# A change to a kernel

A Trainium2 kernel in raw Bass. Each change is traced through the code before it is run; then its result is given, and at the end why.

## The inputs

From the reference program:

~~~python
D_MODEL = 1024
BATCH = 1
SEQ = 512
DEPTH = 2
GRID_W = 64
CTX_LEN = 256
N_Q_HEADS = 8
N_KV_HEADS = 2
GROUP = N_Q_HEADS // N_KV_HEADS
HEAD_DIM = 64
ATTN_WIDTH = N_Q_HEADS * HEAD_DIM
KV_WIDTH = N_KV_HEADS * HEAD_DIM
CONV_WIDTH = D_MODEL - ATTN_WIDTH
IN_WIDTH = ATTN_WIDTH + 2 * KV_WIDTH + 2 * CONV_WIDTH
CONV_KERNEL = 31
CONV_PAD = CONV_KERNEL // 2
WINDOW = 128
BLOCK_Q = 128
SPAN = BLOCK_Q + 2 * WINDOW
D_FF = -(-8 * D_MODEL // (3 * 256)) * 256
ROPE_BASE = 10000.0
ROPE_HALF = HEAD_DIM // 2
ROPE_FREQS = HEAD_DIM // 4
EPS = 1e-6
NEG_INF = -1e30
SCALE = HEAD_DIM ** -0.5
kernel_name = "hybrid_swa_conformer_dit"
_drawn_inputs = setup_inputs
def setup_inputs(seed: int = 0) -> dict:
    key = jax.random.key(seed)
    ks = jax.random.split(key, 20)
    f32 = jnp.float32
    nrm = lambda k, shape, s: jax.random.normal(k, shape, f32) * s
    return {
        "x": nrm(ks[0], (BATCH, SEQ, D_MODEL), 1.0),
        "c": nrm(ks[1], (BATCH, D_MODEL), 1.0),
        "ctx": nrm(ks[2], (BATCH, CTX_LEN, D_MODEL), 1.0),
        "c_ctx": nrm(ks[3], (D_MODEL,), 1.0),
        "w_ada": nrm(ks[4], (DEPTH, D_MODEL, 6 * D_MODEL), D_MODEL ** -0.5),
        "b_ada": nrm(ks[5], (DEPTH, 6 * D_MODEL), 0.02),
        "g_mix": 1.0 + nrm(ks[6], (DEPTH, D_MODEL), 0.05),
        "w_in": nrm(ks[7], (DEPTH, D_MODEL, IN_WIDTH), D_MODEL ** -0.5),
        "attn_sink": nrm(ks[8], (DEPTH, N_Q_HEADS), 1.0),
        "w_dw": nrm(ks[9], (DEPTH, CONV_KERNEL, CONV_WIDTH), CONV_KERNEL ** -0.5),
        "b_dw": nrm(ks[10], (DEPTH, CONV_WIDTH), 0.02),
        "ln_g": 1.0 + nrm(ks[11], (DEPTH, CONV_WIDTH), 0.05),
        "ln_b": nrm(ks[12], (DEPTH, CONV_WIDTH), 0.02),
        "g_attn_out": 1.0 + nrm(ks[13], (DEPTH, ATTN_WIDTH), 0.05),
        "g_conv_out": 1.0 + nrm(ks[14], (DEPTH, CONV_WIDTH), 0.05),
        "w_out": nrm(ks[15], (DEPTH, D_MODEL, D_MODEL), D_MODEL ** -0.5),
        "g_ffn": 1.0 + nrm(ks[16], (DEPTH, D_MODEL), 0.05),
        "w_gate_up": nrm(ks[17], (DEPTH, D_MODEL, 2 * D_FF), D_MODEL ** -0.5),
        "w_down": nrm(ks[18], (DEPTH, D_FF, D_MODEL), D_FF ** -0.5),
        "g_final": 1.0 + nrm(ks[19], (D_MODEL,), 0.05),
    }
def setup_inputs(seed=0):
    import zlib
    import numpy as np
    out = dict(_drawn_inputs(seed))
    spreads = {}
    factors = {'attn_sink': 8.0, 'b_dw': 3.931, 'ln_b': 5.275}
    for name, (base, spread) in spreads.items():
        noise = np.random.default_rng([zlib.crc32(name.encode()), seed]).standard_normal(out[name].shape)
        drawn = base * np.exp(spread * noise) if base else spread * noise
        out[name] = __import__('jax').numpy.asarray(drawn.astype(out[name].dtype))
    for name, factor in factors.items():
        out[name] = (out[name] * factor).astype(out[name].dtype)
    return out
~~~

## The kernel

This version passes the check below. Parts that the changes do not touch are left out, as marked.

~~~python
import math
from contextlib import ExitStack
import numpy as np
import concourse.bass as bass
from concourse import mybir
F32, F32R, BF16 = mybir.dt.float32, mybir.dt.float32r, mybir.dt.bfloat16
ALU, ACT, AX = mybir.AluOpType, mybir.ActivationFunctionType, mybir.AxisListType
P = 128
D = 1024
DT = D // P
DEPTH = 2
N, L = 512, 256
T = N + L
TB, NB, LB = T // P, N // P, L // P
HEADS, KV, HD = 8, 2, 64
# ... lines 16 to 18 left out
CT = CW // P
# ... lines 20 to 22 left out
HW = HC + L + 2
# ... lines 24 to 28 left out
SCALE = HD ** -0.5
# ... lines 30 to 51 left out
FIRST, USES = {}, {}
# ... lines 53 to 74 left out
class Chain:
    def __init__(self, engine, sem):
        self.engine, self.sem, self.n = engine, sem, 0
    def link(self, instruction):
        instruction.then_inc(self.sem, 1)
        self.n += 1
        self.engine.wait_ge(self.sem, self.n)
def hybrid_backbone(nc, xT, params, w_ada, w_conv, w_mix, w_out, w_gu, w_dn0, w_dn1, w_dn2,
                    rope, ident_in, masks_in, out):
    with ExitStack() as ctx:
        def sb(name, shape, dt=F32):
            return ctx.enter_context(nc.sbuf_tensor(name, shape, dt))
        def sem(name):
            return ctx.enter_context(nc.semaphore(name))
# ... lines 89 to 102 left out
        tmp = [sb(f"tmp{j}", [P, T]) for j in range(2)]
        act_out = sb("act_out", [P, T])
        rs = sb("inv_root", [P, T])
        shifted = sb("shift_product", [P, 2, 2])
        shifted_rot = sb("shift_product_rotated", [P, 2])
# ... lines 108 to 115 left out
        cosT = sb("cosT", [P, N])
        sinT = sb("sinT", [P, N])
# ... lines 118 to 132 left out
        with ExitStack() as h_scope:
            hH = h_scope.enter_context(nc.sbuf_tensor("h_high", [P, DT, HW], F32R))
            hL = h_scope.enter_context(nc.sbuf_tensor("h_low", [P, DT, HW], F32R))
            with ExitStack() as s:
                z = s.enter_context(nc.sbuf_tensor("z_padded", [P, CT, ZW], F32))
                cv = s.enter_context(nc.sbuf_tensor("conv", [P, CT, T], F32))
                K2 = s.enter_context(nc.sbuf_tensor("k_stacked", [P, KV, 2, T], F32R))
                Q2 = s.enter_context(nc.sbuf_tensor("q_stacked", [P, HEADS, T], F32R))
            with ExitStack() as s:
                conv_high = s.enter_context(nc.sbuf_tensor("conv_high", [P, CT, ZW], F32R))
                conv_low = s.enter_context(nc.sbuf_tensor("conv_low", [P, CT, T], F32R))
                s.enter_context(nc.sbuf_tensor("gap_k_stacked", [P, KV * 2 * T], F32))
                attn_high = s.enter_context(nc.sbuf_tensor("attn_high", [P, CT, T], F32R))
                attn_low = s.enter_context(nc.sbuf_tensor("attn_low", [P, CT, T], F32R))
            with ExitStack() as s:
                s.enter_context(nc.sbuf_tensor("gap_z_conv", [P, CT * (ZW + T)], F32))
                s.enter_context(nc.sbuf_tensor("gap_k", [P, KV * 2 * T + HEADS * T - 2 * SH * RW], F32))
# ... lines 150 to 152 left out
            with ExitStack() as s:
                s.enter_context(nc.sbuf_tensor("gap_conv", [P, CT * (ZW + T)], F32))
                ada_in_u = s.enter_context(nc.sbuf_tensor("ada_in_u", [P, AGW], F32))
            with ExitStack() as s:
                s.enter_context(nc.sbuf_tensor("gap_ff", [P, 2 * max(CHUNKS) * T + 16], F32))
                ada_in_ff = s.enter_context(nc.sbuf_tensor("ada_in_ff", [P, AGW], F32))
            with ExitStack() as s:
                s.enter_context(nc.sbuf_tensor("gap_line", [P, 8], F32))
# ... lines 161 to 168 left out
        with ExitStack() as s:
            prob = s.enter_context(nc.sbuf_tensor("prob", [P, 3, 5 * P], F32))
            V = s.enter_context(nc.sbuf_tensor("v_tokens", [P, TB, KV * HD], F32))
            s.enter_context(nc.sbuf_tensor("gap", [P, CT * HW - 5 * P * 3 - TB * KV * HD], F32))
            aT = s.enter_context(nc.sbuf_tensor("attn_out", [P, CT, T], F32))
            s.enter_context(nc.sbuf_tensor("gap2", [P, CT * (HW - T)], F32))
            PT = s.enter_context(nc.sbuf_tensor("probT", [P, 2, 5, GRP, P], F32))
        bank = ctx.enter_context(nc.psum_tensor("banks", [P, 8, 512], F32))
# ... lines 177 to 192 left out
        slot_free = [sem(f"slot_read_out{j}") for j in range(2)]
# ... lines 194 to 196 left out
        ada_tr, ada_cols = sem("ada_rows_transposed"), sem("ada_columns_ready")
# ... lines 198 to 205 left out
        r_ok, qk_high, q_ok = sem("rope_done"), sem("qk_high_ready"), sem("q_ready")
# ... lines 207 to 213 left out
        ln_d, ln_y, ln_s = sem("conv_centred"), sem("conv_scaled"), sem("conv_silu_done")
        conv_sum, conv_hi, conv_lo = sem("conv_sum_ready"), sem("conv_high_ready"), sem("conv_low_ready")
# ... lines 216 to 219 left out
        dve_self, pool_self = sem("dve_self"), sem("pool_self")
        def col(name, i, layer=0):
            o = (layer * LAYER_COLS if name not in ("g_final", "cond") else 0) + OFF[name] + i
            return par[:, o:o + 1]
# ... lines 224 to 227 left out
        def mod_cols(context):
            return [(0, 0, N), (1, HC, HW)] if context else [(0, 0, N // 2), (1, N // 2, HC)]
# ... lines 230 to 259 left out
        ADA_IN = {(0, "u"): 1, (0, "qkv"): 2, (0, "gu0"): 3, (0, "gu1"): 4, (0, "dn1"): 5}
        ON_PE = ("u", "qkv")
        SUM_IN, TURN_IN = {(0, "dn0"): 3, (0, "dn1"): 4, (0, "gu2"): 5}, {(0, "qkv"): 1}
# ... lines 263 to 272 left out
        V_TILE, LAST_Q = 4, 5
        ROPE_INDEX = {0: 0, 1: 1, 2: 2, 3: 3, LAST_Q: 4}
# ... lines 275 to 288 left out
        def _(sp):
# ... lines 290 to 308 left out
            sp.dma_start(cosT[:], rope[0]).then_inc(rope_in, 16)
            sp.dma_start(sinT[:], rope[1]).then_inc(rope_in, 16)
# ... lines 311 to 341 left out
        def _(pe):
# ... lines 343 to 358 left out
            def ada_turn(g):
                pe.wait_ge(ada_rowed, g + 1)
                for j in range(4):
                    last = nc.tensor.transpose(bank[:, SMALL, P * j:P * j + P], ada_row[g][:, P * j:P * j + P], ident[:])
                last.then_inc(ada_tr, 1)
# ... lines 364 to 368 left out
            def stat_tokens(key, blocks):
                sum_ready(key)
                width = mean_col[:, 0:1] if key[1] in ("n1", "n2") else mean_col[:, 1:2]
                for b in range(blocks):
                    last = mm(bank[:, SMALL, b:b + 1], ssum[:, P * b:P * b + P], width, start=True, stop=True)
                last.then_inc(tok_mm, 1)
            def stat_broadcast(key, blocks):
                if key[1] == "mean":
                    sum_ready(key)
                    pe.wait_ge(conv_ok, (CT - 1) * (key[0] + 1))
                    lat, con = ssum[:, 0:N], ssum[:, N:T]
                else:
                    pe.wait_ge(diag_ok, root_index[key] + 1)
                    if key[1] == "cn":
                        pe.wait_ge(a_ok, group_index[key[0], len(queries(key[0])) - 1] + 1)
                    if key[1] == "an":
                        pe.wait_ge(rs_ok, rs_index[key[0], "cn"] + 1)
                    place = sq[0] if key[1] == "var" else scratch
                    lat, con = place[:, 0:N], place[:, N:T]
                last = mm(bank[:, BC, 0:N], ones[:], lat, start=True, stop=True)
                if blocks > NB:
                    last = mm(bank[:, BC + 1, 0:L], ones[:], con, start=True, stop=True)
                last.then_inc(bc_ok, 1)
# ... lines 392 to 405 left out
            def gemm_block(layer, name, i, j, ktiles, rhsH, rhsL, cols, ready=None, after=()):
                pe.wait_ge(w_low, i * 2 + (2 * FIRST[layer, name] + j + 1))
                if not isinstance(i, int) or USES[layer, name] + i > 0:
                    pe.wait_ge(slot_free[j], i + USES[layer, name])
                tile_product(j, 0, j, ktiles, rhsH, rhsL, 0, cols, ready, after)
            def conv_tile(layer, k):
                j = k % 2
                turn = 2 * layer + k // 2 if j else layer
                pe.wait_ge(wd_in[j], 16 * (turn + 1))
                pe.wait_ge(zr_in[j], 16 * SH * SH * (turn + 1))
# ... lines 416 to 426 left out
            def last_gu(c):
# ... lines 428 to 430 left out
                for i in range(plain):
                    for j in range(2):
                        after = [(7, lambda: stat_tokens(key, NB))] if i + j == 0 else \
                            [(2, lambda: stat_broadcast(key, NB))] if i == 0 else ()
                        gemm_block(layer, name, i, j, DT, hH, hL, mod_cols(False),
                                   (h_ok, h_index[key]) if i + j == 0 else None, after)
                for j in range(2):
                    gemm_block(layer, name, plain, j, DT, hn_high, hn_low, [(0, 0, N)],
                               (hn_ok, 0) if plain and j == 0 else None)
                with pe.Fori(plain + 1, PAIRS_OF[name]) as i:
                    for j in range(2):
                        gemm_block(layer, name, i, j, DT, hn_high, hn_low, [(0, 0, N)])
            def phase(layer, name, ktiles, rhsH, rhsL, cols, ready=None, key=None, blocks=TB):
                pairs = PAIRS_OF[name]
                with_ada = (layer, name) in ADA_IN and name in ON_PE
                after = {0: [], 1: []}
                if (layer, name) in SUM_IN:
                    g = SUM_IN[layer, name]
                    after[1].append((1, lambda: ada_sum(g)))
                    after[1].append((DT - 2, lambda: ada_turn(g)))
                if name == "u" and key is not None:
                    after[1] += [(0, lambda: stat_tokens(key, blocks)), (6, lambda: stat_broadcast(key, blocks))]
                elif key is not None:
                    after[0].append((5 if blocks == TB else 7, lambda: stat_tokens(key, blocks)))
                    after[1].append((0 if blocks == TB else 2, lambda: stat_broadcast(key, blocks)))
                if (layer, name) in TURN_IN:
                    after[name == "u"].append((3, lambda: ada_turn(TURN_IN[layer, name])))
                loop = not with_ada and name != "u"
                for i in range(1 if loop else pairs):
                    for j in range(2):
                        gemm_block(layer, name, i, j, ktiles, rhsH, rhsL, cols, ready if i + j == 0 else None,
                                   after[j] if i == 0 else ())
# ... lines 463 to 467 left out
                if loop:
                    with pe.Fori(1, pairs) as i:
                        for j in range(2):
                            gemm_block(layer, name, i, j, ktiles, rhsH, rhsL, cols)
            def out_phase(layer, name, blocks):
                high, low = (conv_high, conv_low) if name == "ob" else (attn_high, attn_low)
                for t in range(DT):
# ... lines 475 to 477 left out
                    if t >= 2 or name == "oa":
                        pe.wait_ge(slot_free[m], USES[layer, name] + t // 2)
                    if name == "ob" and t == 0:
                        pe.wait_ge(conv_lo, CT * (layer + 1))
                    tile_product(j, 4 * m, m, CT, high, low, 0, tok_cols(blocks == TB, False),
                                 (h_ok, h_index[layer, "an"]) if name == "oa" and t == 0 else None)
                    if name == "ob" and t == 0:
                        stat_broadcast((layer, "cn"), blocks)
                    if name == "ob" and t == 2:
# ... lines 487 to 492 stand in the diff
                unit0 = GRP * group_index[layer, 0]
                def scores(n):
                    q, i = order[n]
                    g, b, keys = qs[q]
                    u = unit0 + n
                    if n == 0:
                        pe.wait_ge(k_ok, layer + 1)
                        pe.wait_ge(q_ok, CT * layer + 2)
                        pe.wait_ge(conv_ok, (CT - 1) * (layer + 1))
                    if n < 2:
                        pe.wait_ge(slot_free[n], USES[layer, "ob"])
                    if i == 0 and q == len(qs) // 2:
                        pe.wait_ge(q_ok, CT * (layer + 1))
# ... lines 506 to 508 left out
                    parts, at = [], first
                    for tiles in KEY_TILES[b]:
                        parts += [(at, P * len(tiles), Q2[:, g * GRP + i, P * b:P * b + P],
                                   key_columns(K2[:, g, part, :], tiles)) for part in range(2)]
                        at += P * len(tiles)
                    if b < NB:
                        place, m0, m1 = MASK_AT[b][0], *MASK_AT[b][1:]
                        parts.append((first + P * place, P * (m1 - m0), identb[:],
                                      maskb[:, m0:m1, :].rearrange("p m t -> p (m t)")))
                    in_bank = [at // 512 for at, *_ in parts]
                    for m, (at, w, lhs, rhs) in enumerate(parts):
# ... lines 520 to 522 left out
                def turn(n):
# ... lines 524 to 533 left out
                def values(q, m):
                    g, b, keys = qs[q]
                    n = group_index[layer, q]
                    if m == 0:
                        pe.wait_ge(pt_ok, GRP * (n + 1))
                        if q == 0:
                            pe.wait_ge(rs_ok, rs_index[layer, "var"] + 1)
# ... lines 541 to 549 left out
                gemm_block(layer, "qkv", 2, 1, DT, hH, hL, mod_cols(blocks == TB),
                           after=[(4, lambda: scores(0))])
                if turn_last:
                    ada_turn(ADA_IN[layer, "qkv"])
# ... lines 554 to 556 left out
                pe.wait_ge(ada_cols, AG * (layer + 1))
                for b in range(TB):
                    last = nc.tensor.transpose(wide[:, 512 * PTB + P * b:512 * PTB + P * b + P],
                                               tmp[0][:, P * b:P * b + P], ident[:])
                last.then_inc(v_tr, 1)
                scores(3)
                for n in range(len(order)):
                    turn(n)
# ... lines 565 to 578 left out
            for k in range(DT):
                ada_unit((0, k))
                if k == 2:
                    stat_tokens((0, "n1"), TB)
                elif k == 4:
                    stat_broadcast((0, "n1"), TB)
# ... lines 585 to 587 left out
            ada_turn(0)
            keep_busy(9)
            for layer in range(DEPTH):
                context = layer == 0
                blocks = TB if context else NB
                pe.wait_ge(sh_ok, 2 * layer + 1)
                phase(layer, "u", DT, hH, hL, mod_cols(context), (h_ok, h_index[layer, "n1"]),
                      (layer, "n1") if layer else None, TB)
                for i in range(PAIRS_OF["qkv"]):
# ... lines 597 to 614 stand in the diff
                out_phase(layer, "oa", blocks)
                pe.wait_ge(sh_ok, 2 * layer + 2)
                for c, tiles in enumerate(CHUNKS):
                    if layer:
                        last_gu(c)
                    else:
                        phase(layer, f"gu{c}", DT, hH, hL, mod_cols(context), (h_ok, h_index[layer, "n2"]) if c == 0 else None,
# ... lines 622 to 624 left out
            stat_tokens((DEPTH, "n1"), NB)
            stat_broadcast((DEPTH, "n1"), NB)
        @block.scalar
        def _(act):
            f = nc.scalar.activation
            def split_high(layer, name, i, j):
                step = 4 if name in ("oa", "ob") else 2
                done = 2 * USES[layer, name] + (2 * j + 2 if step == 4 else j + 1)
                act.wait_ge(gemm, i * step + done)
                act.wait_ge(raw_in[j], i * 16 + 16 * (FIRST[layer, name] + 2))
                k = ktiles_after(layer, name, i)
                f(wH[j][:, 0:k, :], raw[j][:, 0:k, :], ACT.Copy).then_inc(w_high, 1)
# ... lines 637 to 645 left out
            def root(key, blocks):
                act.wait_ge(tok_mm, root_index[key] + 1)
                f(per_tok[:, 0, 0:blocks], bank[:, SMALL, 0:blocks], ACT.Sqrt, bias=eps[:]).then_inc(tok_root, 1)
            def copy_root(key, width):
                act.wait_ge(bc_ok, stat_index[key] + 1)
                to = sq[1] if key[1] == "var" else rs
                f(to[:, 0:width], wide[:, 512 * BC:512 * BC + width], ACT.Copy).then_inc(rs_ok, 1)
            def high(k, src, scales):
                for a, b, scale in scales:
                    last = f(hH[:, k, hcols(a, b)], src[:, a:b], ACT.Copy, scale=scale)
                last.then_inc(high_ok, 1)
            def shift_high(layer, shift):
                for at in (N, HW - 2):
                    last = f(hH[:, :, at:at + 2], mod[:, layer, shift * DT:(shift + 1) * DT, :], ACT.Copy)
# ... lines 660 to 665 left out
            def ada_after(layer, name):
                if (layer, name) in ADA_IN and name in ON_PE:
                    ada_rows(ADA_IN[layer, name])
            def conv_copy(layer, k, width):
                act.wait_ge(conv_mm, (CT - 1) * layer + k)
                f(cv[:, k, 0:width], wide[:, 512 * BC:512 * BC + width], ACT.Identity, bias=col("b_dw", k, layer))\
                    .then_inc(conv_ok, 1)
            def q_high(layer, t, width):
                head, j = 2 * (ROPE_INDEX[t] - 1), t % 2
                act.wait_ge(r_ok, 5 * layer + ROPE_INDEX[t] + 1)
                f(Q2[0:HD, head, 0:width], tmp[j][0:HD, 0:width], ACT.Copy)
                f(Q2[HD:P, head + 1, 0:width], tmp[j][HD:P, 0:width], ACT.Copy).then_inc(qk_high, 1)
# ... lines 678 to 691 stand in the diff
                order = [(q, i) for q in range(len(qs)) for i in range(GRP)]
                unit0 = GRP * group_index[layer, 0]
                def exponential(n):
                    u, (q, i) = unit0 + n, order[n]
                    w, c = P * len(qs[q][2]), u % 4
# ... lines 697 to 699 left out
                    f(probs[u % 4][:, 0:w], score_place(u, qs[q][2]), ACT.Exp,
                      bias=nmax[:, c:c + 1], scale=SCALE, accum_out=psums[:, c:c + 1])
                    f(esink[:, c:c + 1], col("sink", qs[q][0] * GRP + i, layer), ACT.Exp,
                      bias=nmax[:, c:c + 1]).then_inc(exp_ok, 1)
# ... lines 704 to 725 left out
            f(cond[:, :, 0:2], par[:, OFF["cond"]:OFF["cond"] + 2 * DT].rearrange("p (k v) -> p k v", v=2),
              ACT.Silu).then_inc(cond_ok, 1)
# ... lines 728 to 735 left out
            root((0, "n1"), TB)
# ... lines 737 to 739 left out
            act.wait_ge(ada_cols, 1)
            shift_high(0, 0)
            for k in range(DT):
                high(k, x[:, k, :], gains(0, 0, True, k))
            first_high(1)
            for layer in range(DEPTH):
# ... lines 746 to 755 stand in the diff
                    act.wait_ge(slot_free[1], USES[layer, "u"] + i + 1)
                    if CT * layer + i:
                        act.wait_ge(z_ok, CT * layer + i)
                    for a, b, v in streams(context):
                        last = f(act_out[:, a:b], tmp[1][:, a:b], ACT.Sigmoid, bias=shifted[:, 1, v:v + 1])
# ... lines 761 to 775 stand in the diff
                        act.wait_ge(r_ok, 5 * layer + 1)
                        for g in range(KV):
                            for half in range(2):
                                last = f(K2[HD * half:HD * half + HD, g, 0, :], tmp[0][HD * g:HD * g + HD, :], ACT.Copy)
                        last.then_inc(qk_high, 1)
                        conv_copy(layer, CT - 1, width)
                        act.wait_ge(k_low, layer + 1)
                        for g in range(KV):
# ... lines 784 to 793 stand in the diff
                last.then_inc(v_ok, 1)
                ada_after(layer, "qkv")
                attention(layer, width)
                root((layer, "cn"), blocks)
                act.wait_ge(a_ok, group_index[layer, len(queries(layer)) - 1] + 1)
# ... lines 799 to 801 left out
                for t in range(DT):
                    if t % 2:
                        split_high(layer, "ob", t // 4, t // 2 % 2)
                    if t == 2:
                        root((layer, "an"), blocks)
# ... lines 807 to 810 left out
                for t in range(DT):
                    if t % 2:
                        split_high(layer, "oa", t // 4, t // 2 % 2)
                    act.wait_ge(slot_free[t % 2], USES[layer, "oa"] + t // 2 + 1)
# ... lines 815 to 818 left out
                root((layer, "n2"), blocks)
                act.wait_ge(slot_free[1], USES[layer, "gu0"])
                copy_root((layer, "n2"), width)
                for c, tiles in enumerate(CHUNKS):
                    gu, dn = f"gu{c}", f"dn{c}"
                    ff = layer * FT + sum(CHUNKS[:c])
                    def gu_pair(i, first=False):
                        split_high(layer, gu, i, 0)
                        act.wait_ge(slot_free[0], i + (USES[layer, gu] + 1))
                        for a, b, v in streams(context):
                            last = f(act_out[:, a:b], tmp[0][:, a:b], ACT.Silu, bias=shifted[:, 0, v:v + 1])
# ... lines 830 to 832 left out
                        split_high(layer, gu, i, 1)
                        act.wait_ge(ff_ok, i + (ff + 1))
                        f(ffH[layer][:, i, 0:width], tmp[1][:, 0:width], ACT.Copy).then_inc(ff_high, 1)
                    def normal_high(first, last):
                        for k in range(first, last):
                            act.wait_ge(hn_scaled, k + 1)
                            f(hn_high[:, k, :], hn[:, k % HN_RING, :], ACT.Identity,
                              bias=mod[:, layer, 3 * DT + k, 0:1]).then_inc(hn_hi, 1)
                    def gu_normal(i):
                        split_high(layer, gu, i, 0)
                        f(act_out[:, 0:N], bank[:, 0, 0:N], ACT.Silu).then_inc(slot_free[0], 1)
                        split_high(layer, gu, i, 1)
                        act.wait_ge(slot_free[1], i + (USES[layer, gu] + 1))
                        f(ffH[layer][:, i, 0:N], tmp[1][:, 0:N], ACT.Copy).then_inc(ff_high, 1)
# ... lines 847 to 859 left out
                    def dn_pair(i, more=True, first=False):
                        for j in range(2):
# ... lines 862 to 865 left out
                            if c == 2:
                                n, t = sq_index[layer, "dn2"], i * 2 + j
                                act.wait_ge(slot_free[j], i + (USES[layer, dn] + 1))
                                if layer + 1 < DEPTH:
                                    for a, b, v in streams(True):
                                        last = f(hH[:, t, hcols(a, b)], x[:, t, a:b], ACT.Copy,
                                                 scale=gain[:, layer + 1, 0, bass.ds(t, 1), v])
# ... lines 873 to 875 left out
                    if c == 2 and layer + 1 < DEPTH:
                        act.wait_ge(ada_cols, AG * (layer + 1) + 1)
                        act.wait_ge(gemm, 2 * USES[layer, "dn2"])
# ... lines 879 to 889 left out
        def _(dve):
            chain = Chain(dve, dve_self)
            tt, stt, ts = nc.vector.tensor_tensor, nc.vector.scalar_tensor_tensor, nc.vector.tensor_scalar
            def f32(ap):
                return ap.bitcast(F32)
            def split_low(layer, name, i, j):
                dve.wait_ge(w_high, i * 2 + (2 * FIRST[layer, name] + j + 3))
                k = ktiles_after(layer, name, i)
                tt(wL[j][:, 0:k, :], raw[j][:, 0:k, :], f32(wH[j][:, 0:k, :]), ALU.subtract).then_inc(w_low, 1)
            def add_square(series, layer, k, width):
                n = sq_index[layer, series] + k
                dve.wait_ge(sq_ok, n + 1)
                if k:
                    dve.wait_ge(sq_used, n)
                    tt(ssum[:, 0:width], ssum[:, 0:width], sq[n % 2][:, 0:width], ALU.add).then_inc(sq_used, 1)
# ... lines 905 to 909 left out
            def diagonal(key, blocks):
                n = root_index[key] + 1
                place = var_diag if key[1] == "var" else diag
                dve.wait_ge(tok_root, n)
                chain.link(nc.vector.reciprocal(per_tok[:, 1, 0:blocks], per_tok[:, 0, 0:blocks]))
                for b in range(blocks):
                    last = ts(place[:, b, :], ident[:], per_tok[:, 1, b:b + 1], None, ALU.mult)
                last.then_inc(diag_ok, 1)
# ... lines 918 to 929 left out
            def scale_product(slot, context):
                src, like = product(slot, context)
                nc.vector.tensor_copy(shifted[:, slot, :], shift_cols(slot))
                tt(like(tmp[slot]), src, like(rs), ALU.mult).then_inc(slot_free[slot], 1)
            def ada_columns(g):
# ... lines 935 to 950 left out
                nc.vector.tensor_copy(marks[:, 1:2], mod[:, layer, 16 * gg, 0:1]).then_inc(ada_cols, 1)
# ... lines 952 to 969 left out
            def update(layer, slot, use, gate, t, context):
                dve.wait_ge(slot_free[slot], use)
# ... lines 972 to 975 left out
                last.then_inc(slot_free[slot], 1)
            def gate_out(layer, name, t, context):
                n = DT * layer + t
                dve.wait_ge(gemm, 2 * USES[layer, name] + t + 1)
                if n >= 2:
                    dve.wait_ge(x_added, n - 1)
                for a, b, v in streams(context):
                    last = stt(out=tmp[t % 2][:, a:b], in0=bank[:, 2 * (t % 2) + (a >= N), 0:b - a],
                               scalar=mod[:, layer, 2 * DT + t, v:v + 1], in1=rs[:, a:b], op0=ALU.mult, op1=ALU.mult)
                last.then_inc(slot_free[t % 2], 1)
            def attention(layer, width, context):
# ... lines 987 to 994 left out
                def neg_max(n):
# ... lines 996 to 998 left out
                    ts(nmax[:, c:c + 1], mx[:, c:c + 1], -SCALE, nsink[:, layer, h:h + 1], ALU.mult, ALU.min)\
                        .then_inc(max_ok, 1)
                def add_sink(n):
                    u, c = unit0 + n, (unit0 + n) % 4
                    dve.wait_ge(exp_ok, u + 1)
                    tt(psums[:, c:c + 1], psums[:, c:c + 1], esink[:, c:c + 1], ALU.add).then_inc(sink_ok, 1)
# ... lines 1005 to 1008 left out
                def divide(n):
                    u, w = unit0 + n, P * len(qs[order[n][0]][2])
                    dve.wait_ge(recip_ok, u + 1)
                    ts(probs[u % 4][:, 0:w], probs[u % 4][:, 0:w], psums[:, u % 4:u % 4 + 1], None, ALU.mult)\
# ... lines 1013 to 1020 left out
                rope_product(layer, LAST_Q, context)
                ada_after(layer, "qkv")
                for n in range(-3, len(order)):
# ... lines 1024 to 1027 left out
                    if 0 <= n + 2 < len(order):
                        invert(n + 2)
                    if n + 4 < len(order):
                        neg_max(n + 4)
                    if 0 <= n + 2 < len(order):
# ... lines 1033 to 1044 stand in the diff
                    if n % GRP == 0 and n >= 2 * GRP:
                        group_out(n // GRP - 2)
                group_out(len(qs) - 2)
                group_out(len(qs) - 1)
            def rope_product(layer, t, context):
                dve.wait_ge(gemm, 2 * USES[layer, "qkv"] + t + 1)
                if t == 2:
                    dve.wait_ge(k_low, layer + 1)
# ... lines 1053 to 1079 stand in the diff
                ts(nsink[:, layer, :], par[:, o:o + HEADS], -1.0, None, ALU.mult).then_inc(nsink_ok, 1)
            for k in range(DT):
                add_square("x", 0, k, T)
            sum_done("x", 0, DT)
            def first_low(j):
                dve.wait_ge(w_high, j + 1)
                tt(wL[j][:], raw[j][:], f32(wH[j][:]), ALU.subtract).then_inc(w_low, 1)
            dve.wait_ge(const_in, 16)
            dve.wait_ge(nsink_ok, DEPTH)
            diagonal((0, "n1"), TB)
# ... lines 1090 to 1092 left out
            for k in range(DT):
                low(k, k, x[:, k, :], gains(0, 0, True, k))
            first_low(1)
            dve.wait_ge(rope_in, 32)
            for layer in range(DEPTH):
# ... lines 1098 to 1103 stand in the diff
                    if first == 0:
                        dve.wait_ge(zpad, layer + 1)
                    for j in range(first, last):
                        for a, b, v in streams(context):
                            at = (CC if v else 0) + j
                            zt, acc = z[:, 0, at:at + b - a], cv[:, 0, a:b]
                            if j == 0:
                                made = ts(acc, zt, col("w_dw", j, layer), col("b_dw", 0, layer), ALU.mult, ALU.add)
                            else:
                                made = stt(out=acc, in0=zt, scalar=col("w_dw", j, layer), in1=acc, op0=ALU.mult, op1=ALU.add)
                        if j == TAPS - 1:
                            made.then_inc(conv0_ok, 1)
                        else:
                            chain.link(made)
                def u_pair(i):
# ... lines 1119 to 1125 stand in the diff
                    scale_product(1, context)
                    split_low(layer, "u", i, 1)
                    dve.wait_ge(slot_free[0], use + 1)
                    dve.wait_ge(gate_ok, i + gates_before(layer, "u") + 1)
                    for a, b, v in streams(context):
                        at = PAD if a == 0 else CC + PAD
                        last = stt(out=z[:, i, at:at + b - a], in0=tmp[0][:, a:b], scalar=shifted[:, 0, v:v + 1],
                                   in1=act_out[:, a:b], op0=ALU.add, op1=ALU.mult)
                    last.then_inc(z_ok, 1)
                    dve.wait_ge(z_ok, CT * layer + i + 1)
                for i in range(PAIRS_OF["u"]):
                    u_pair(i)
# ... lines 1138 to 1145 stand in the diff
                            for a, b, _v in streams(context):
# ... lines 1147 to 1156 stand in the diff
                        for g in range(KV):
                            own = slice(HD * g, HD * g + HD)
                            last = tt(K2[own, g, 1, :], tmp[0][own, :], f32(K2[own, g, 0, :]), ALU.subtract)
                        last.then_inc(k_low, 1)
                    if t == 1:
                        ada_after(layer, "u")
                rope_product(layer, V_TILE, True)
                q_low(layer, V_TILE - 1, width)
                attention(layer, width, context)
                diagonal((layer, "cn"), blocks)
# ... lines 1167 to 1171 left out
                for t in range(DT):
                    gate_out(layer, "ob", t, context)
                    if t % 2:
                        split_low(layer, "ob", t // 4, t // 2 % 2)
                    if t == 2:
                        diagonal((layer, "an"), blocks)
                    if t == 4:
                        dve.wait_ge(bc_ok, stat_index[layer, "an"] + 1)
                        for k in range(CT):
                            stt(out=aT[:, k, 0:width], in0=aT[:, k, 0:width], scalar=col("g_attn", k, layer),
                                in1=wide[:, 512 * BC:512 * BC + width], op0=ALU.mult, op1=ALU.mult).then_inc(an_ok, 1)
                    if t == 6:
                        for k in range(CT):
                            dve.wait_ge(high_ok, h_index[layer, "an"] + k + 1)
                            tt(attn_low[:, k, 0:width], aT[:, k, 0:width], f32(attn_high[:, k, 0:width]),
                               ALU.subtract).then_inc(h_ok, 1)
                n = h_index[layer, "n2"]
                for t in range(DT):
                    dve.wait_ge(gemm, 2 * USES[layer, "oa"] + t + 1)
                    dve.wait_ge(x_added, DT * layer + t + 1)
                    update(layer, t % 2, USES[layer, "oa"] + t // 2, 2, t, context)
                    if t % 2:
                        split_low(layer, "oa", t // 4, t // 2 % 2)
# ... lines 1195 to 1202 left out
                diagonal((layer, "n2"), blocks)
                dve.wait_ge(rs_ok, rs_index[layer, "n2"] + 1)
                for c, tiles in enumerate(CHUNKS):
                    gu, dn = f"gu{c}", f"dn{c}"
                    ff = layer * FT + sum(CHUNKS[:c])
                    def gu_pair(i, between=None):
                        dve.wait_ge(gemm, i * 2 + (2 * USES[layer, gu] + 1))
# ... lines 1210 to 1216 left out
                        dve.wait_ge(gemm, i * 2 + (2 * USES[layer, gu] + 2))
                        scale_product(1, context)
                        split_low(layer, gu, i, 1)
                        dve.wait_ge(slot_free[1], i + (USES[layer, gu] + 1))
# ... lines 1221 to 1229 left out
                    def normal_product(first, last):
                        for k in range(first, last):
                            if k >= HN_RING:
                                dve.wait_ge(hn_ok, k - HN_RING + 1)
                            stt(out=hn[:, k % HN_RING, :], in0=x[:, k, 0:N], scalar=gain[:, layer, 1, k, 0:1],
                                in1=rs[:, 0:N], op0=ALU.mult, op1=ALU.mult).then_inc(hn_scaled, 1)
                    def normal_low(first, last):
                        for k in range(first, last):
                            dve.wait_ge(hn_hi, k + 1)
                            stt(out=hn_low[:, k, :], in0=hn[:, k % HN_RING, :], scalar=mod[:, layer, 3 * DT + k, 0:1],
                                in1=f32(hn_high[:, k, :]), op0=ALU.add, op1=ALU.subtract).then_inc(hn_ok, 1)
                    def gu_normal(i):
                        split_low(layer, gu, i, 0)
                        dve.wait_ge(gemm, i * 2 + (2 * USES[layer, gu] + 2))
                        dve.wait_ge(slot_free[0], i + (USES[layer, gu] + 1))
                        tt(tmp[1][:, 0:N], bank[:, 2, 0:N], act_out[:, 0:N], ALU.mult).then_inc(slot_free[1], 1)
                        split_low(layer, gu, i, 1)
                        dve.wait_ge(ff_high, i + (ff + 1))
                        tt(ffL[layer][:, i, 0:N], tmp[1][:, 0:N], f32(ffH[layer][:, i, 0:N]), ALU.subtract).then_inc(ff_low, 1)
# ... lines 1249 to 1269 left out
                    def dn_pair(i, more=True):
                        for j in range(2):
# ... lines 1272 to 1274 left out
                            dve.wait_ge(gemm, i * 2 + (2 * USES[layer, dn] + j + 1))
# ... lines 1276 to 1279 left out
                            if c == 2:
# ... lines 1281 to 1290 left out
                                tt(ssum[:, 0:width], ssum[:, 0:width], sq[j][:, 0:width], ALU.add).then_inc(sq_used, 1)
# ... lines 1292 to 1308 left out
            for k in range(DT):
                stt(out=x[:, k, 0:N], in0=x[:, k, 0:N], scalar=col("g_final", k), in1=wide[:, 512 * BC:512 * BC + N],
                    op0=ALU.mult, op1=ALU.mult).then_inc(y_ok, 1)
        @block.gpsimd
        def _(pool):
            chain = Chain(pool, pool_self)
# ... lines 1315 to 1325 left out
            def shift_z(layer, k):
# ... lines 1327 to 1333 left out
                else:
                    pool.wait_ge(gemm, 2 * USES[layer, "u"])
# ... lines 1336 to 1341 left out
            for layer in range(DEPTH):
                if layer:
                    pool.wait_ge(gemm, 2 * USES[layer, "u"])
# ... lines 1345 to 1364 left out
                nc.gpsimd.tensor_tensor(ssum[:, 0:w], ssum[:, 0:w], cv[:, 3, 0:w], ALU.add).then_inc(conv_sum, 1)
# ... lines 1366 to 1377 left out
                pool.wait_ge(bc_ok, stat_index[layer, "mean"] + 1)
# ... lines 1379 to 1383 left out
                nc.gpsimd.tensor_tensor(ssum[:, 0:w], ssum[:, 0:w], cv[:, 3, 0:w], ALU.add).then_inc(conv_sum, 1)
                pool.wait_ge(rs_ok, rs_index[layer, "var"] + 1)
                for k in range(CT):
                    nc.gpsimd.tensor_tensor(z[:, k, 0:w], z[:, k, 0:w], sq[1][:, 0:w], ALU.mult).then_inc(ln_y, 1)
                pool.wait_ge(tok_mm, root_index[layer, "var"] + 1)
                sum_squares("cn")
                for t in range(DT):
                    pool.wait_ge(slot_free[t % 2], USES[layer, "ob"] + t // 2 + 1)
                    nc.gpsimd.tensor_tensor(x[:, t, 0:w], x[:, t, 0:w], tmp[t % 2][:, 0:w], ALU.add).then_inc(x_added, 1)
# ... lines 1393 to 1396 left out
    blocks = np.stack([np.concatenate([w[:, P * k:P * k + P, o:o + P] for k in ks], axis=2)
                       for o, ks in zip(outs, k_tiles)], axis=1)
# ... lines 1399 to 1420 left out
    return rope, np.eye(P, dtype=np.float32), masks
# ... lines 1422 to 1462 left out
~~~

## The check

Each version is built for the chip and then run in the instruction-level simulator with its race detector on. The run must end, and the outputs must be finite and agree with the reference within bounds. A version can fail by a data race, a semaphore race, a deadlock, NaN or inf, wrong values, a read of memory that it has not written, or a refusal by the build. The simulator fills memory that was never written with NaN and refuses most reads of bytes that still belong to an earlier tile.

## Change 1, to the kernel above

~~~diff
--- before.py
+++ after.py
@@ -487,6 +487,10 @@
                         stat_tokens((layer, "an"), blocks)
                     if name == "ob" and t == 4:
                         stat_broadcast((layer, "an"), blocks)
+            def var_tokens(layer, blocks):
+                if layer == 0:
+                    pe.wait_ge(ada_cols, ADA_IN[0, "u"] + 1)
+                stat_tokens((layer, "var"), blocks)
             def attention(layer, blocks):
                 qs = queries(layer)
                 order = [(q, i) for q in range(len(qs)) for i in range(GRP)]
@@ -597,18 +601,21 @@
                     for j in range(2):
                         if 2 * i + j == LAST_Q:
                             break
-                        turn = i + j == 0 and (layer, "qkv") in TURN_IN
-                        keys_or_values = 2 * i + j in (0, V_TILE)
-                        gemm_block(layer, "qkv", i, j, DT, hH, hL, mod_cols(context or keys_or_values),
-                                   after=[(DT - 1, lambda: ada_turn(TURN_IN[layer, "qkv"]))] if turn else
-                                   [(0, lambda: stat_tokens((layer, "var"), blocks)),
-                                    (5, lambda: stat_broadcast((layer, "var"), blocks))] if 2 * i + j == V_TILE else ())
+                        t = 2 * i + j
+                        after = []
+                        if t == 0 and (layer, "qkv") in TURN_IN:
+                            after.append((DT - 1, lambda: ada_turn(TURN_IN[layer, "qkv"])))
+                        if t == 1:
+                            after.append((3 if context else DT - 1, lambda: stat_broadcast((layer, "mean"), blocks)))
+                        if t == 3:
+                            after.append((0 if context else 2, lambda: var_tokens(layer, blocks)))
+                        if t == V_TILE:
+                            after.append((0, lambda: stat_broadcast((layer, "var"), blocks)))
+                        gemm_block(layer, "qkv", i, j, DT, hH, hL, mod_cols(context or t in (0, V_TILE)), after=after)
                         for u in ada_units(layer, "qkv", 2 * i + j):
                             ada_unit(u)
                         if ("qkv", 2 * i + j) in CONV_AFTER:
                             conv_tile(layer, CONV_AFTER["qkv", 2 * i + j])
-                        if 2 * i + j == 1:
-                            stat_broadcast((layer, "mean"), blocks)
                 attention(layer, blocks)
                 stat_tokens((layer, "cn"), blocks)
                 out_phase(layer, "ob", blocks)
@@ -678,14 +685,14 @@
             def conv_norm(layer, n, width):
                 if n in (20, 21):
                     split_high(layer, "qkv", 2, n - 20)
-                elif n == 5:
+                elif n == 8:
                     q_high(layer, LAST_Q, width)
-                elif n in (8, 9, 10, 11):
-                    k = n - 8
+                elif n in (9, 10, 11, 12):
+                    k = n - 9
                     act.wait_ge(ln_s, CT * layer + k + 1)
                     square("cn", layer, k, cv[:, k, 0:width])
-                elif n in (12, 13, 14, 15):
-                    k = n - 12
+                elif n in (13, 14, 15, 16):
+                    k = n - 13
                     f(conv_high[:, k, 0:width], cv[:, k, 0:width], ACT.Copy, scale=col("g_conv", k, layer)).then_inc(conv_hi, 1)
             def attention(layer, width):
                 qs = queries(layer)
@@ -746,10 +753,12 @@
                 context = layer == 0
                 width, blocks = (T, TB) if context else (N, NB)
                 if layer:
+                    split_high(layer, "u", 0, 0)
                     root((layer, "n1"), TB)
                     copy_root((layer, "n1"), T)
                 for i in range(PAIRS_OF["u"]):
-                    split_high(layer, "u", i, 0)
+                    if layer == 0 or i:
+                        split_high(layer, "u", i, 0)
                     if i == 3:
                         conv_copy(layer, 1, width)
                     split_high(layer, "u", i, 1)
@@ -761,15 +770,23 @@
                     last.then_inc(gate_ok, 1)
                 ada_after(layer, "u")
                 conv_copy(layer, 2, width)
+                def swish(k):
+                    act.wait_ge(ln_y, CT * layer + k + 1)
+                    f(cv[:, k, 0:width], z[:, k, 0:width], ACT.Silu, bias=col("ln_b", k, layer),
+                      scale=col("ln_g", k, layer)).then_inc(ln_s, 1)
+                early = CT - 1 if context else CT
                 for t in range(V_TILE):
                     split_high(layer, "qkv", t // 2, t % 2)
-                    if t == 2:
+                    if t == 1:
                         for k in range(CT):
                             act.wait_ge(ln_d, CT * layer + k + 1)
                             f(cv[:, k, 0:width], z[:, k, 0:width], ACT.Square).then_inc(dev_ok, 1)
+                    if t == 2:
+                        root((layer, "var"), blocks)
                     if t == 3:
-                        root((layer, "var"), blocks)
                         copy_root((layer, "var"), width)
+                        for k in range(early):
+                            swish(k)
                     if t:
                         q_high(layer, t, width)
                     else:
@@ -784,10 +801,8 @@
                             other = HD * (1 - g)
                             last = f(K2[other:other + HD, g, 1, :], K2[HD * g:HD * g + HD, g, 1, :].bitcast(F32), ACT.Copy)
                         last.then_inc(k_ok, 1)
-                for k in range(CT):
-                    act.wait_ge(ln_y, CT * layer + k + 1)
-                    f(cv[:, k, 0:width], z[:, k, 0:width], ACT.Silu, bias=col("ln_b", k, layer),
-                      scale=col("ln_g", k, layer)).then_inc(ln_s, 1)
+                for k in range(early, CT):
+                    swish(k)
                 act.wait_ge(slot_free[0], USES[layer, "qkv"] + 3)
                 for a, b, v in streams(True):
                     last = f(tmp[0][:, a:b], tmp[0][:, a:b], ACT.Identity, bias=shifted[:, 0, v:v + 1])
@@ -1033,12 +1048,12 @@
                         divide(n + 2)
                     if n in (22, 23):
                         split_low(layer, "qkv", 2, n - 22)
-                    if n == 3:
-                        rope_turn(layer, LAST_Q, context)
-                    if n == 6:
-                        q_low(layer, LAST_Q, width)
-                    if n in (16, 17, 18, 19):
-                        k = n - 16
+                    if n in (1, 3, 5, 7):
+                        rope_turn(layer, LAST_Q, context, (n // 2,))
+                    if n in (9, 10):
+                        q_low(layer, LAST_Q, width, (n - 9,))
+                    if n in (17, 18, 19, 20):
+                        k = n - 17
                         dve.wait_ge(conv_hi, CT * layer + k + 1)
                         stt(out=conv_low[:, k, 0:width], in0=cv[:, k, 0:width], scalar=col("g_conv", k, layer),
                             in1=f32(conv_high[:, k, 0:width]), op0=ALU.mult, op1=ALU.subtract).then_inc(conv_lo, 1)
@@ -1053,27 +1068,34 @@
                 elif t > 2:
                     dve.wait_ge(q_ok, CT * layer + t - 2)
                 scale_product(t % 2, context)
-            def rope_turn(layer, t, context):
+            def rope_turn(layer, t, context, parts=(0, 1, 2, 3)):
                 turned = [(m + FREQS) % 32 for m in range(32)]
                 j = t % 2
                 r, rot = tmp[j], scratch
-                if layer + t:
-                    dve.wait_ge(r_ok, 5 * layer + ROPE_INDEX[t])
-                dve.wait_ge(slot_free[j], USES[layer, "qkv"] + t // 2 + 1)
-                nc.vector.stream_shuffle(shifted_rot[:], shifted[:, j, :], turned)
-                chain.link(nc.vector.stream_shuffle(rot[:, 0:N], r[:, 0:N], turned))
-                if context:
-                    ts(r[:, N:T], r[:, N:T], shifted[:, j, 1:2], None, ALU.add)
-                stt(out=rot[:, 0:N], in0=rot[:, 0:N], scalar=shifted_rot[:, 0:1], in1=sinT[:], op0=ALU.add, op1=ALU.mult)
-                chain.link(stt(out=r[:, 0:N], in0=r[:, 0:N], scalar=shifted[:, j, 0:1], in1=cosT[:], op0=ALU.add,
-                               op1=ALU.mult))
-                tt(r[:, 0:N], r[:, 0:N], rot[:, 0:N], ALU.add).then_inc(r_ok, 1)
-            def q_low(layer, t, width):
+                if 0 in parts:
+                    if layer + t:
+                        dve.wait_ge(r_ok, 5 * layer + ROPE_INDEX[t])
+                    dve.wait_ge(slot_free[j], USES[layer, "qkv"] + t // 2 + 1)
+                    nc.vector.stream_shuffle(shifted_rot[:], shifted[:, j, :], turned)
+                    chain.link(nc.vector.stream_shuffle(rot[:, 0:N], r[:, 0:N], turned))
+                    if context:
+                        ts(r[:, N:T], r[:, N:T], shifted[:, j, 1:2], None, ALU.add)
+                if 1 in parts:
+                    stt(out=rot[:, 0:N], in0=rot[:, 0:N], scalar=shifted_rot[:, 0:1], in1=sinT[:], op0=ALU.add,
+                        op1=ALU.mult)
+                if 2 in parts:
+                    chain.link(stt(out=r[:, 0:N], in0=r[:, 0:N], scalar=shifted[:, j, 0:1], in1=cosT[:], op0=ALU.add,
+                                   op1=ALU.mult))
+                if 3 in parts:
+                    tt(r[:, 0:N], r[:, 0:N], rot[:, 0:N], ALU.add).then_inc(r_ok, 1)
+            def q_low(layer, t, width, parts=(0, 1)):
                 head, j = 2 * (ROPE_INDEX[t] - 1), t % 2
                 dve.wait_ge(qk_high, 5 * layer + ROPE_INDEX[t] + 1)
-                tt(Q2[HD:P, head, 0:width], tmp[j][0:HD, 0:width], f32(Q2[0:HD, head, 0:width]), ALU.subtract)
-                tt(Q2[0:HD, head + 1, 0:width], tmp[j][HD:P, 0:width], f32(Q2[HD:P, head + 1, 0:width]),
-                   ALU.subtract).then_inc(q_ok, 1)
+                if 0 in parts:
+                    tt(Q2[HD:P, head, 0:width], tmp[j][0:HD, 0:width], f32(Q2[0:HD, head, 0:width]), ALU.subtract)
+                if 1 in parts:
+                    tt(Q2[0:HD, head + 1, 0:width], tmp[j][HD:P, 0:width], f32(Q2[HD:P, head + 1, 0:width]),
+                       ALU.subtract).then_inc(q_ok, 1)
             dve.wait_ge(par_in, 16)
             for layer in range(DEPTH):
                 o = layer * LAYER_COLS + OFF["sink"]
@@ -1098,6 +1120,7 @@
                 context = layer == 0
                 width, blocks = (T, TB) if context else (N, NB)
                 if layer:
+                    split_low(layer, "u", 0, 0)
                     diagonal((layer, "n1"), TB)
                 dve.wait_ge(rs_ok, rs_index[layer, "n1"] + 1)
                 def taps(first, last):
@@ -1119,7 +1142,8 @@
                     use = USES[layer, "u"] + i
                     dve.wait_ge(gemm, 2 * use + 1)
                     scale_product(0, context)
-                    split_low(layer, "u", i, 0)
+                    if layer == 0 or i:
+                        split_low(layer, "u", i, 0)
                     if i:
                         taps(10 * i - 10, 10 * i - 5)
                     dve.wait_ge(gemm, 2 * use + 2)
@@ -1138,8 +1162,6 @@
                     if i:
                         taps(10 * i - 5, 10 * i + (i == 3))
                 for t in range(V_TILE):
-                    rope_product(layer, t, context or t == 0)
-                    split_low(layer, "qkv", t // 2, t % 2)
                     if t == 1:
                         dve.wait_ge(bc_ok, stat_index[layer, "mean"] + 1)
                         for k in range(CT):
@@ -1147,10 +1169,12 @@
                                 last = stt(out=z[:, k, a:b], in0=wide[:, 512 * BC + a:512 * BC + b], scalar=-1.0 / CW,
                                            in1=cv[:, k, a:b], op0=ALU.mult, op1=ALU.add)
                             last.then_inc(ln_d, 1)
-                    if t == 3:
-                        diagonal((layer, "var"), blocks)
+                    rope_product(layer, t, context or t == 0)
+                    split_low(layer, "qkv", t // 2, t % 2)
                     if t > 1:
                         q_low(layer, t - 1, width)
+                    if t == 2:
+                        diagonal((layer, "var"), blocks)
                     rope_turn(layer, t, context or t == 0)
                     if t == 0:
                         dve.wait_ge(qk_high, 5 * layer + 1)
~~~

### Trace

1. Hunks in diff order.
- PE gains `var_tokens`: in layer 0 a wait `ada_cols >= ADA_IN[0,"u"]+1`, then the variance tokens into bank SMALL.
- PE qkv loop: the mean broadcast (banks BC, BC+1) moves from after tile 1 to inside tile 1. Variance tokens move from tile 4 to tile 3, and the variance broadcast from step 5 to step 0 of tile 4.
- ACT `conv_norm`: `q_high(LAST_Q)` goes from n=5 to 8, squares to 9..12, `conv_high` to 13..16.
- ACT, layer 1: `split_high("u",0,0)` goes ahead of `root`/`copy_root`.
- ACT qkv loop: deviation squares at t=1, `root` at t=2, `copy_root` and swishes at t=3. Remaining swishes stay after the loop.
- DVE attention: `rope_turn` in four parts at n=1,3,5,7, `q_low` halves at 9,10, `conv_low` at 17..20.
- DVE layer 1: `split_low("u",0,0)` before `diagonal`. Mean subtraction goes before `rope_product(1)`; `diagonal(var)` goes to t=2.

2. Weight pipeline, needed for everything else. `gemm_block` waits `w_low >= 2*FIRST + 2i + j + 1`; `split_low` for a tile waits `w_high` at `+j+3`. So the split at tile t makes the weights of tile t+2. `slot_free[j]` for tile t needs the DVE's `scale_product` of tile t-2.

3. Layer 1 "u". ACT's early `split_high` waits `gemm >= 2*USES+1`, the end of tile u0. Could u0 need the n1 statistics? In `phase`, name "u" with a key puts them in `after[1]`, at steps 0 and 6 of tile 1. Tile u0 finishes without them. ACT then splits, DVE's `split_low` gets its `w_high`, and `root` waits `tok_mm` from tile 1. The removed splits are guarded by `if layer == 0 or i`, so the count is still one per tile. The overwrite of `wL[0]` is ordered after tile u0 through `gemm` and then `w_high`.

4. Mean broadcast inside tile 1. DVE at t=1 now waits `bc_ok` before making `split_low(0,1)` and `slot_free[1]`. Does tile 1 need either? Its weights came from the split at u's last tile, and its slot was freed by u's last `scale_product(1)`. No cycle there. The broadcast waits `conv_ok >= 3*(layer+1)`, the third ACT copy, issued in ACT's t=0 after `r_ok` and K high. Those need only tile 0 and DVE's t=0. ACT's t=1 `split_high` does wait for tile 1, but the copy is ahead of it.

5. That copy waits for `conv_mm` of convolution tile 3. If `CONV_AFTER` placed that tile after ("qkv",1), the broadcast inside tile 1 would wait for work behind it on the PE. The table is in left-out lines; printed lines do not settle it. Placement after tile 0 closes the wait.

6. Data of the mean. The DVE reads `cv` and bank BC and writes `z`. Copies of cv 1..3 are ordered by `conv_ok`, PE and then `bc_ok`; cv 0 is the DVE's own, chained. Bank BC's last reader, the conv copy, is covered by the same `conv_ok` wait. The convolution's DMA reads of `z` precede `conv_mm`, so they precede this write.

7. Variance tokens in tile 3. Tile 3 needs DVE's t=1 (`split_low`, `scale_product(1)`): both follow `bc_ok`, already reached in tile 1. `sum_ready` needs the Pool sum, which needs `dev_ok` from ACT t=1, which needs `ln_d`. All precede tile 3. Overwriting SMALL in layer 0: `ada_turn(1)` wrote it in tile 0 and DVE reads it in `ada_after(layer,"u")` at the end of t=1. `ada_cols` is 1 after group 0 and 2 after group 1; the wait is for 1+1=2. In layer 1 the earlier SMALL user was n1, whose broadcast waited `diag_ok`, after ACT's read.

8. Root and diagonal at t=2. ACT: `split_high(1,0)`, then `root` waits `tok_mm` from tile 3. DVE at t=2: `rope_product(2)`, `split_low`, `q_low(1)`, then `diagonal` waits `tok_root`. Tile 3 needs nothing from after this diagonal. `q_low(1)` waits `qk_high` 5*layer+2, given in ACT t=1 before root. No cycle.

9. Broadcast at tile 4, step 0. Tile 4 needs the weights and slot from DVE t=2, both ahead of `diagonal`, and `diag_ok`. BC's mean reads by the DVE precede `diagonal`, whose chained reciprocal and `diag_ok` order them. ACT at t=3 waits in `copy_root`, but its `split_high(1,1)` came first, so DVE t=3's split goes on. `sq[0]` holds the diagonal until `bc_ok`; `sq[1]` is written by ACT and read by Pool after `rs_ok`.

10. Early swishes. They wait `ln_y` from Pool, which depends on `rs_ok`. Layer 0 does k=0..2 in the loop and k=3 after it; layer 1 does all four. `ln_s` increments stay four. Pool's read of squared `cv` precedes tokens, root and `rs_ok`, so overwriting `cv` is ordered. `q_high(3)` comes later, and DVE waits for it only in `q_low(3)` after the loop.

11. Split rope in attention. Part 0's shuffle is linked before part 2 overwrites `r`. Part 1's unlinked write of `rot` is followed by part 2's link on the same strict-FIFO engine. The Trainium skill says a DVE program order alone does not protect a read; the wait on the later linked instruction stands before part 3 reads. Does someone else use `scratch` between n=1 and 7? The cn diagonal comes after attention. `tmp[1]` lives until n=10; printed attention work on PE transposes only `tmp[0]`.

12. Order of waits between ACT and DVE. `r_ok` is now given at DVE n=7 and needed at ACT n=8: a distance of 1, where it was 2 (3 to 5). If DVE step 7 has `add_sink(9)` ahead of it, ACT must have issued `exponential(9)` before `conv_norm(8)`. The old pair demanded only 5 before 5. The exact lead of `exponential` is in lines left out. `q_low` keeps distance 1 (8 to 9), `conv_low` distance 4 (13 to 17).

13. PE needs `q_ok >= CT*(layer+1)` at q=len/2: n=16 in layer 1, n=24 in layer 0. `neg_max(16)` is issued in DVE step 12, after `q_low` at 10. No cycle. `conv_high` writes over `z` at 13..16, after squares waited for `ln_s` of every k; `conv_low` writes over `cv` only after `conv_hi`.

14. Weighing. No fault is closed on printed lines. Two margins rest on unseen lines: the place of convolution tile 3, and ACT's lead in attention. Either would give a deadlock. The riskiest new access is the SMALL overwrite in tile 3, closed by `pe.wait_ge(ada_cols, ADA_IN[0, "u"] + 1)`. The forecast is a pass.

Verdict before the run: it passes the check (chance of passing: 77 in 100).

### Result

The version passed the check. It also gave the right result on a Trainium2 chip.

## Why change 1 passed

A near version failed with a data race:

~~~text
PsumBankConflict: PSUM bank conflict (core 0): PE WRITE(banks) and the earlier DVE READ(banks) both use PSUM bank 5, partitions 0-31, and nothing orders them: the earlier instruction is DVE instruction #167 and engine PE is only synchronized with DVE instructions through #159.
Prior Instruction I-8653 : DVE TensorTensor out=[dt.float32@mod_set+33:[[192, 128], [2, 16]]] in=[dt.float32@banks_set+2561:[[4096, 128], [32, 4], [128, 4]], dt.float32@par_set+16:[[270, 128], [1, 16]]] op=AluOpType.add  update:S[dve_self]++1
[cut]
~~~

From that version to this one:

~~~diff
--- before.py
+++ after.py
@@ -488,4 +488,8 @@
                     if name == "ob" and t == 4:
                         stat_broadcast((layer, "an"), blocks)
+            def var_tokens(layer, blocks):
+                if layer == 0:
+                    pe.wait_ge(ada_cols, ADA_IN[0, "u"] + 1)
+                stat_tokens((layer, "var"), blocks)
             def attention(layer, blocks):
                 qs = queries(layer)
@@ -605,5 +609,5 @@
                             after.append((3 if context else DT - 1, lambda: stat_broadcast((layer, "mean"), blocks)))
                         if t == 3:
-                            after.append((0 if context else 2, lambda: stat_tokens((layer, "var"), blocks)))
+                            after.append((0 if context else 2, lambda: var_tokens(layer, blocks)))
                         if t == V_TILE:
                             after.append((0, lambda: stat_broadcast((layer, "var"), blocks)))
~~~

The easiest place to break was the move of the variance tokens from tile `V_TILE` to the first step of tile 3 in layer 0. They write bank `SMALL`. `ada_turn(1)` filled that bank in tile 0, and the DVE reads it in `ada_after(layer, "u")`, the last thing in its t=1 trip. Tile 3's own waits reach only `scale_product(1, ...)` and `split_low` of t=1, both issued earlier. `pe.wait_ge(ada_cols, ADA_IN[0, "u"] + 1)`, that is 2, supplies the missing order. It makes no cycle: DVE's t=1 needs tile 1, not tile 3.

The near version lacks that wait. Its message names bank 5 (offset 2561 = 5·512 + 1) and a DVE add from `banks` into `mod_set+33`. That offset fits group 1: columns from 16, second stream, 2·16 + 1. PE was synchronized only through #159, while the read is #167. The PE write is likely the token matmul.

Before the change, tile 4 waited for DVE's t=2 work, which follows the read on the same strict-FIFO queue. The deciding rule is the message's, and the PSUM skill page agrees: two engines on one bank and quadrant must be ordered.

The trace in hindsight. The forecast was right, and step 7 decided it: it found the bank's DVE reader and the wait for 2. It did not test the added wait for a cycle.

Step 6 is false in "cv 0 is the DVE's own, chained". Only taps before the last are linked; the last does `made.then_inc(conv0_ok, 1)`. Its printed order before the mean subtraction comes from the linked instructions of `rope_turn` at t=0, which follow it on the DVE's strict-FIFO queue. The path through the sum and `bc_ok` rests on Pool's wait, in left-out lines.

Step 5 rested on the unseen `CONV_AFTER`, and step 12 guessed the `add_sink` index. The completed run settles both deadlock doubts.

To carry over. When a write to a shared PSUM bank moves to an earlier tile, find the last engine that reads the bank's old contents, and check that a wait covers that read itself and not merely earlier work on the same queue.
